# A change to a kernel

A Trainium2 kernel in raw Bass. Each change is traced through the code before it is run; then its result is given, and at the end why.

## The reference

~~~python
import jax, jax.numpy as jnp
from jax import lax
import numpy as np
D_MODEL = 1024
BATCH = 1
SEQ = 512
DEPTH = 2
N_MIXERS = 2
N_HEADS = 16
HEAD_DIM = D_MODEL // N_HEADS
Q_BLOCK = 128
SGU_CHUNK = 128
SGU_WIDTH = 2 * D_MODEL
SGU_GROUPS = 16
SGU_GROUP_DIM = SGU_WIDTH // SGU_GROUPS
FFN_HIDDEN = ((8 * D_MODEL // 3 + 255) // 256) * 256
N_ATTN_LAYERS = (DEPTH + 1) // 2
N_SGU_LAYERS = DEPTH // 2
NORM_EPS = 1e-6
LN_EPS = 1e-5
kernel_name = "fox_gmlp_interleaved_hybrid"
def rms_norm(x, w):
    xf = x.astype(jnp.float32)
    y = xf * lax.rsqrt(jnp.mean(xf * xf, axis=-1, keepdims=True) + NORM_EPS)
    return (y * w.astype(jnp.float32)).astype(x.dtype)
def forgetting_attention(h, w_in, b_f, w_out):
    B, S, _ = h.shape
    proj = h @ w_in
    q, k, v, f_logit = jnp.split(proj, [D_MODEL, 2 * D_MODEL, 3 * D_MODEL], axis=-1)
    q = q.reshape(B, S, N_HEADS, HEAD_DIM).transpose(0, 2, 1, 3)
    k = k.reshape(B, S, N_HEADS, HEAD_DIM).transpose(0, 2, 1, 3)
    v = v.reshape(B, S, N_HEADS, HEAD_DIM).transpose(0, 2, 1, 3)
    log_f = jax.nn.log_sigmoid((f_logit + b_f).astype(jnp.float32))
    c = jnp.cumsum(log_f, axis=1).transpose(0, 2, 1)
    n_blk = S // Q_BLOCK
    q_blk = q.reshape(B, N_HEADS, n_blk, Q_BLOCK, HEAD_DIM).transpose(2, 0, 1, 3, 4)
    c_blk = c.reshape(B, N_HEADS, n_blk, Q_BLOCK).transpose(2, 0, 1, 3)
    k_pos = jnp.arange(S)
    scale = HEAD_DIM ** -0.5
    def attend(args):
        qb, cb, start = args
        s = jnp.einsum('bhqd,bhkd->bhqk', qb, k, preferred_element_type=jnp.float32) * scale
        s = s + cb[..., :, None] - c[:, :, None, :]
        q_pos = start + jnp.arange(Q_BLOCK)
        s = jnp.where(k_pos[None, :] <= q_pos[:, None], s, -jnp.inf)
        p = jax.nn.softmax(s, axis=-1).astype(v.dtype)
        return jnp.einsum('bhqk,bhkd->bhqd', p, v)
    o = lax.map(attend, (q_blk, c_blk, jnp.arange(n_blk) * Q_BLOCK))
    o = o.transpose(1, 0, 3, 2, 4).reshape(B, S, D_MODEL)
    return o @ w_out
def spatial_gating_mixer(h, w_in, ln_g, ln_b, w_s, b_s, w_out):
    B, S, _ = h.shape
    z = jax.nn.gelu(h @ w_in, approximate=False)
    u, v = jnp.split(z, 2, axis=-1)
    vf = v.astype(jnp.float32)
    mu = jnp.mean(vf, axis=-1, keepdims=True)
    var = jnp.mean(jnp.square(vf - mu), axis=-1, keepdims=True)
    vn = ((vf - mu) * lax.rsqrt(var + LN_EPS) * ln_g.astype(jnp.float32)
          + ln_b.astype(jnp.float32)).astype(v.dtype)
    vc = vn.reshape(B, S // SGU_CHUNK, SGU_CHUNK, SGU_GROUPS, SGU_GROUP_DIM)
    w_causal = jnp.tril(w_s)
    mixed = jnp.einsum('gts,bcsgd->bctgd', w_causal, vc) + b_s.T[:, :, None]
    gated = u * mixed.reshape(B, S, SGU_WIDTH)
    return gated @ w_out
def swiglu_ffn(h, w_in, w_out):
    g, u = jnp.split(h @ w_in, 2, axis=-1)
    return (jax.nn.silu(g) * u) @ w_out
def setup_inputs(seed: int = 0) -> dict:
    key = jax.random.key(seed)
    ks = jax.random.split(key, 20)
    f32 = jnp.float32
    D = D_MODEL
    def nrm(k, shape, fan_in):
        return jax.random.normal(k, shape, f32) * (fan_in ** -0.5)
    def gain(k, shape):
        return 1.0 + 0.05 * jax.random.normal(k, shape, f32)
    x = jax.random.normal(ks[0], (BATCH, SEQ, D), f32)
    mixer_norm_w = gain(ks[1], (DEPTH, D))
    attn_w_in = nrm(ks[2], (N_ATTN_LAYERS, D, 3 * D + N_HEADS), D)
    attn_b_f = jax.random.uniform(ks[3], (N_ATTN_LAYERS, N_HEADS), f32, 1.0, 6.0)
    attn_w_out = nrm(ks[4], (N_ATTN_LAYERS, D, D), D)
    sgu_w_in = nrm(ks[5], (N_SGU_LAYERS, D, 2 * SGU_WIDTH), D)
    sgu_ln_g = gain(ks[6], (N_SGU_LAYERS, SGU_WIDTH))
    sgu_ln_b = 0.02 * jax.random.normal(ks[7], (N_SGU_LAYERS, SGU_WIDTH), f32)
    sgu_w_s = nrm(ks[8], (N_SGU_LAYERS, SGU_GROUPS, SGU_CHUNK, SGU_CHUNK), SGU_CHUNK)
    sgu_b_s = 1.0 + 0.1 * jax.random.normal(ks[9], (N_SGU_LAYERS, SGU_GROUPS, SGU_CHUNK), f32)
    sgu_w_out = nrm(ks[10], (N_SGU_LAYERS, SGU_WIDTH, D), SGU_WIDTH)
    ffn_norm_w = gain(ks[11], (DEPTH, D))
    ffn_w_in = nrm(ks[12], (DEPTH, D, 2 * FFN_HIDDEN), D)
    ffn_w_out = nrm(ks[13], (DEPTH, FFN_HIDDEN, D), FFN_HIDDEN)
    final_norm_w = gain(ks[14], (D,))
    return {"x": x, "mixer_norm_w": mixer_norm_w, "attn_w_in": attn_w_in,
            "attn_b_f": attn_b_f, "attn_w_out": attn_w_out, "sgu_w_in": sgu_w_in,
            "sgu_ln_g": sgu_ln_g, "sgu_ln_b": sgu_ln_b, "sgu_w_s": sgu_w_s,
            "sgu_b_s": sgu_b_s, "sgu_w_out": sgu_w_out, "ffn_norm_w": ffn_norm_w,
            "ffn_w_in": ffn_w_in, "ffn_w_out": ffn_w_out, "final_norm_w": final_norm_w}
def reference(x, mixer_norm_w, attn_w_in, attn_b_f, attn_w_out, sgu_w_in, sgu_ln_g,
              sgu_ln_b, sgu_w_s, sgu_b_s, sgu_w_out, ffn_norm_w, ffn_w_in, ffn_w_out,
              final_norm_w):
    for i in range(DEPTH):
        h = rms_norm(x, mixer_norm_w[i])
        j = i // N_MIXERS
        if i % N_MIXERS == 0:
            x = x + forgetting_attention(h, attn_w_in[j], attn_b_f[j], attn_w_out[j])
        else:
            x = x + spatial_gating_mixer(h, sgu_w_in[j], sgu_ln_g[j], sgu_ln_b[j],
                                         sgu_w_s[j], sgu_b_s[j], sgu_w_out[j])
        x = x + swiglu_ffn(rms_norm(x, ffn_norm_w[i]), ffn_w_in[i], ffn_w_out[i])
    return rms_norm(x, final_norm_w)
_drawn_inputs = setup_inputs
def setup_inputs(seed=0):
    import zlib
    import numpy as np
    out = dict(_drawn_inputs(seed))
    spreads = {}
    factors = {'sgu_ln_g': 3.29, 'sgu_ln_b': 8.0}
    for name, (base, spread) in spreads.items():
        noise = np.random.default_rng([zlib.crc32(name.encode()), seed]).standard_normal(out[name].shape)
        drawn = base * np.exp(spread * noise) if base else spread * noise
        out[name] = __import__('jax').numpy.asarray(drawn.astype(out[name].dtype))
    for name, factor in factors.items():
        out[name] = (out[name] * factor).astype(out[name].dtype)
    return out
~~~

## The kernel

This version passes the check below. Parts that the changes do not touch are left out, as marked.

~~~python
from contextlib import ExitStack
import concourse.bass as bass
from concourse import mybir
F32 = mybir.dt.float32
F32R = mybir.dt.float32r
ALU = mybir.AluOpType
ACT = mybir.ActivationFunctionType
P = 128
T = 512
D = 1024
KD = D // P
TT = T // P
H = 16
HD = D // H
PAIRS = H // 2
STEPS = 2 * TT
# ... lines 17 to 22 left out
KC = 8
NORM_EPS = 1e-6
# ... lines 25 to 28 left out
CHUNK0, TILE0 = {}, {}
_c = _t = 0
for _name, _chunks, _tiles in PHASES:
    CHUNK0[_name], TILE0[_name] = _c, _t
# ... lines 33 to 35 left out
RES0 = {"ao": 0, "out0": 8, "so": 16, "out1": 24}
# ... lines 37 to 65 left out
def wait_tile(eng, e, first_done, pair, w_used, chunk):
    if e == 0:
        eng.wait_ge(first_done, pair + 1)
    else:
        eng.wait_ge(w_used, chunk + 1)
def trunk_kernel(nc, x, mixer_norm_w, attn_w_in, attn_b_f, attn_w_out, sgu_w_in, sgu_ln_g, sgu_ln_b,
                 sgu_w_s, sgu_b_s, sgu_w_out, ffn_norm_w, ffn_w_in, ffn_w_out, final_norm_w, out):
    ctx = ExitStack()
    with ctx:
# ... lines 75 to 77 left out
        def place(name, shape, dt=F32):
            size = 4
# ... lines 80 to 97 left out
        sq = place("sq", [P, 2, T])
        sqsum = place("sqsum", [P, T])
        ident = place("ident", [P, P])
        ones = place("ones", [P, P])
        nw = place("nw", [P, 32])
        nw_rows = place("nw_rows", [32, P])
        rcol = place("rcol", [P, TT])
        cols = place("cols", [P, 4, TT])
# ... lines 106 to 108 left out
        xsq = place("xsq", [P, TT])
# ... lines 110 to 157 left out
        bank = [ctx.enter_context(nc.psum_tensor(f"bank{b}", [P, T], F32)) for b in range(8)]
        dense = bank[0:4]
        ps_s = bank[4:6]
        ps_t, ps_o = bank[6], bank[7]
        x_loaded = [sem(f"x_loaded{t}") for t in range(TT)]
        nw_loaded = sem("nw_loaded")
# ... lines 164 to 174 left out
        w_used = sem("w_used")
# ... lines 176 to 180 left out
        x_turned = sem("x_turned")
        nw_turned = sem("nw_turned")
        nw_ready = sem("nw_ready")
        x_done = sem("x_done")
        xh_done = sem("xh_done")
        xl_done = sem("xl_done")
        sq_done = sem("sq_done")
        sq_added = sem("sq_added")
        summed = sem("summed")
        mean_done = sem("mean_done")
# ... lines 191 to 229 left out
        y_copied = sem("y_copied")
# ... lines 231 to 236 left out
        w_view = {
            "v": attn_w_in[0].rearrange("(k p) n -> p k n", p=P),
            "qk": attn_w_in[0].rearrange("(k p) n -> p k n", p=P),
            "ao": attn_w_out[0].rearrange("(k p) n -> p k n", p=P),
# ... lines 241 to 243 left out
            "su": sgu_w_in[0].rearrange("(k p) n -> p k n", p=P),
            "so": sgu_w_out[0].rearrange("(k p) n -> p k n", p=P),
            "in1": ffn_w_in[1].rearrange("(k p) n -> p k n", p=P),
            "out1": ffn_w_out[1].rearrange("(k p) n -> p k n", p=P),
        }
        def apart(eng):
            eng.sem_inc(passed[eng.engine], 1)
        block = ctx.enter_context(nc.Block())
        @block.sync
# ... lines 253 to 260 stand in the diff
                    sp.dma_start(dst, src).then_inc(w_loaded[slot], 16)
            def whole(phase, slot, n, col, k0=0, ks=KC):
                h = ks // 2
                load(slot, n, [(raw[:, slot, 0:h, :], w_view[phase][:, k0:k0 + h, bass.ds(col, CW)]),
                               (raw[:, slot, h:ks, :], w_view[phase][:, k0 + h:k0 + ks, bass.ds(col, CW)])])
            for c in range(4):
                whole("v", c % 2, c, 2 * D + c * CW)
                if c == 1:
                    sp.wait_ge(wf_cleared, 1)
                    sp.dma_start(wf[:, :, 0:H], w_view["v"][:, :, 3 * D:3 * D + H]).then_inc(wf_loaded, 16)
                    sp.dma_start(bf[:, :], attn_b_f.rearrange("l (h a) -> (l h) a", a=1)).then_inc(wf_loaded, 16)
            def load_qk(p, slot):
                w = w_view["qk"]
                load(slot, CHUNK0["qk"] + p, [(raw[:, slot, :, 0:P], w[:, :, bass.ds(p * P, P)]),
                                              (raw[:, slot, :, P:CW], w[:, :, bass.ds(p * P + D, P)])])
            def load_c(p, slot):
                ge(sp, s_shifted, STEPS * (p - 1))
                sp.dma_start(c_bc[:, slot, :, :], c_dram[bass.ds(p * 2, 2), :].partition_broadcast(P))\
                    .then_inc(c_loaded[slot], 16)
            load_qk(0, 0)
            load_qk(1, 1)
            sp.wait_ge(c_ready, 1)
            sp.dma_start(c_dram, cT[:, :]).then_inc(c_stored, 16)
            sp.wait_ge(c_stored, 16)
# ... lines 285 to 317 left out
            sp.wait_ge(w_used, CHUNK0["sv"])
            sp.dma_start(ws[:, :, :], sgu_w_s[0].rearrange("g t s -> t g s")).then_inc(ws_loaded, 16)
            stream("sv", 4, columns("sv", GW), 1)
            def load_ln(c, slot):
                ge(sp, gated, 2 * (c - 1))
                for dst, src in ((gbc, sgu_ln_g[0:1, bass.ds(c * CW, CW)]), (bbc, sgu_ln_b[0:1, bass.ds(c * CW, CW)]),
                                 (sbc, sgu_b_s.rearrange("l g t -> l (g t)")[:, bass.ds(c * CW, CW)])):
                    sp.dma_start(dst[:, slot, :], src.partition_broadcast(P)).then_inc(ln_loaded[slot], 16)
# ... lines 326 to 335 left out
            for t in range(TT):
                sp.wait_ge((y_scaled_dve, y_scaled_act)[t % 2], t // 2 + 1)
                sp.dma_start(out[0, t * P:(t + 1) * P, :], y[:, t, :]).then_inc(stored, 16)
            sp.wait_ge(stored, 16 * TT)
        @block.gpsimd
        def _(pool):
            step = Count(pool_step)
            nc.gpsimd.memset(ones[:, :], 1.0).then_inc(consts, 1)
# ... lines 344 to 357 left out
            def add_square(r, slot):
                pool.wait_ge(sq_done, r + 1)
                ge(pool, sq_added, r)
                nc.gpsimd.tensor_tensor(sqsum[:, :], sqsum[:, :], sq[:, slot, :], ALU.add).then_inc(sq_added, 1)
# ... lines 362 to 368 left out
            def ffn(layer):
                with Loop(pool, 0, KF // 2) as i:
                    for b in range(2):
                        pool.wait_ge(silu_done, i * 2 + (layer * KF + b + 1))
                        nc.gpsimd.tensor_tensor(tmp[:, b, :], tmp[:, b, :], rms[:, :], ALU.mult).then_inc(gr_done, 1)
# ... lines 374 to 379 left out
            def gains(c, slot):
                pool.wait_ge(vc_done, (c + 1) * TT)
                pool.wait_ge(ln_loaded[slot], c * 24 + (48 - 24 * slot))
                for g in range(2):
# ... lines 384 to 389 left out
                    nc.gpsimd.tensor_tensor(v, v, bias, ALU.add).then_inc(vn_done, 1)
# ... lines 391 to 399 left out
        def _(act):
            def upper(slot, n, ks=KC, parts=1):
                for _ in upper_parts(slot, n, ks, parts):
                    pass
            def upper_parts(slot, n, ks=KC, parts=1):
                act.wait_ge(w_loaded[slot], n * 16 + (32 - 16 * slot))
                ge(act, w_used, n - 1)
                for q in range(parts):
                    k0, k1 = ks * q // parts, ks * (q + 1) // parts
                    ins = nc.scalar.activation(wh[:, slot, k0:k1, :], raw[:, slot, k0:k1, :], ACT.Copy)
# ... lines 410 to 412 left out
            def residual(name, k, slot, norm):
                r = k + RES0[name]
                act.wait_ge(tile_free, k + (TILE0[name] + 1))
                if norm < 4:
                    w = nw[:, bass.ds(k + NORM_ROW[norm], 1)]
                    nc.scalar.activation(xh[:, bass.ds(k, 1), :].rearrange("p a t -> p (a t)"),
                                         xT[:, bass.ds(k, 1), :].rearrange("p a t -> p (a t)"),
                                         ACT.Copy, scale=w).then_inc(xh_done, 1)
                ge(act, sq_added, r - 1)
                apart(act)
                nc.scalar.activation(sq[:, slot, :], xT[:, bass.ds(k, 1), :].rearrange("p a t -> p (a t)"),
                                     ACT.Square).then_inc(sq_done, 1)
            def norm_root(norm):
                act.wait_ge(mean_done, norm + 1)
                nc.scalar.activation(cols[:, 0, :], cols[:, 1, :], ACT.Sqrt).then_inc(std_done, 1)
# ... lines 428 to 433 stand in the diff
                if t > 0:
                    act.wait_ge(xsq_done, t)
# ... lines 436 to 449 stand in the diff
            act.wait_ge(wf_loaded, 32)
            nc.scalar.activation(wfh[:, :, :], wf[:, :, :], ACT.Copy).then_inc(wf_hi, 1)
            nc.scalar.activation(mask[:, :], mask32[:, :], ACT.Copy).then_inc(identr_done, 1)
            nc.scalar.activation(identr[:, :], ident[:, :], ACT.Copy).then_inc(identr_done, 1)
            upper(0, 2)
            upper(1, 3)
# ... lines 456 to 459 left out
            upper(0, 4)
            upper(1, 5)
            def exps(p, s, b):
                i, n = s % TT, (s % TT + 1) * P
                S0 = p * STEPS + s
# ... lines 465 to 468 left out
            def copy_turned(p, s):
                n = (s % TT + 1) * P
                S0 = p * STEPS + s
# ... lines 472 to 478 left out
            def attend(p, b, first, last):
                split = upper_parts(b, p + (CHUNK0["qk"] + 2), KC, TT)
                for s in range(STEPS):
# ... lines 482 to 486 left out
                    elif not first:
                        copy_turned(p - 1, STEPS - 1)
                    next(split, None)
                if last:
                    copy_turned(p, STEPS - 1)
                    out_upper(p)
            attend(0, 0, True, False)
            with Loop(act, 0, PAIRS // 2 - 1) as i:
                attend(i * 2 + 1, 1, False, False)
                attend(i * 2 + 2, 0, False, False)
            attend(PAIRS - 1, 1, False, True)
            def residual_pass(name, norm, cuts):
                per = 2 * len(cuts)
# ... lines 500 to 510 stand in the diff
                else:
                    with Loop(act, 0, 2) as i:
                        half(i)
            def ffn_in(name, layer, norm):
                norm_root(norm)
                norm_rows(norm)
                with Loop(act, 0, KF // 2) as j:
                    for e in range(2):
                        act.wait_ge(tile_free, j * 4 + (TILE0[name] + e + 1))
                        nc.scalar.activation(tmp[:, e, :], tmp[:, e, :], ACT.Silu).then_inc(silu_done, 1)
                    upper(0, j * 2 + (CHUNK0[name] + 2))
                    for e in range(2):
                        act.wait_ge(tile_free, j * 4 + (TILE0[name] + e + 3))
                        nc.scalar.activation(ah[:, bass.ds(j * 2 + e, 1), :].rearrange("p a t -> p (a t)"),
                                             tmp[:, 2 + e, :], ACT.Copy).then_inc(ah_done, 1)
                    upper(1, j * 2 + (CHUNK0[name] + 3))
            residual_pass("ao", 1, (8,))
# ... lines 528 to 534 stand in the diff
                        act.wait_ge(tile_free, i * 4 + (TILE0["sv"] + 2 * b + t // 2 + 1))
# ... lines 536 to 541 stand in the diff
                for b in range(2):
# ... lines 543 to 553 stand in the diff
                if n == 11:
                    nc.scalar.activation(cols[0:1, 2, 0:1], eps[0:1, 2:3], ACT.Sqrt)
                if n % 3 == 2:
                    for e in range(2):
                        k = n // 3 * 2 + e
                        residual("out1", k, e, 4)
                if n + 2 < 12:
                    upper(n % 2, CHUNK0["out1"] + n + 2, 6 if n % 3 == 0 else KC)
                if n == 0:
                    act.wait_ge(w_used, CHUNK0["out1"])
# ... lines 564 to 567 left out
            act.wait_ge(y_copied, KD)
# ... lines 569 to 571 left out
        def _(dve):
            step = Count(dve_step)
            def chained(ins):
                dve.wait_ge(dve_step, step.inc(ins))
            def tile_of(buf, k):
                return buf[:, bass.ds(k, 1), :].rearrange("p a t -> p (a t)")
            def lower_parts(slot, n, ks=KC, parts=1):
                dve.wait_ge(w_hi, n + 1)
                ge(dve, w_used, n - 1)
                for q in range(parts):
                    k0, k1 = ks * q // parts, ks * (q + 1) // parts
                    ins = nc.vector.tensor_tensor(wl[:, slot, k0:k1, :], raw[:, slot, k0:k1, :],
                                                  wh[:, slot, k0:k1, :].bitcast(F32), ALU.subtract)
# ... lines 585 to 587 left out
            def lower(slot, n, ks=KC):
                for _ in lower_parts(slot, n, ks):
                    pass
            def input_lower(r, k, norm):
                dve.wait_ge(xh_done, r + (KD + 1))
                nc.vector.scalar_tensor_tensor(out=tile_of(xl, k), in0=tile_of(xT, k),
                                               scalar=nw[:, bass.ds(k + NORM_ROW[norm], 1)],
                                               in1=tile_of(xh, k).bitcast(F32), op0=ALU.mult,
                                               op1=ALU.subtract).then_inc(xl_done, 1)
            def newton(out_, mean, root, r, t):
                chained(nc.vector.reciprocal(r, root))
                chained(nc.vector.tensor_tensor(t, r, r, ALU.mult))
                chained(nc.vector.tensor_tensor(t, t, mean, ALU.mult))
                chained(nc.vector.tensor_scalar(t, t, -0.5, 1.5, ALU.mult, ALU.add))
                return nc.vector.tensor_tensor(out_, r, t, ALU.mult)
            def norm_scale(norm):
                if norm > 0:
# ... lines 605 to 612 stand in the diff
            dve.wait_ge(consts, 6)
            dve.wait_ge(nw_turned, 1)
# ... lines 615 to 630 stand in the diff
                .then_inc(wf_lo, 1)
            def values(c, m):
                for t in range(TT):
                    if t % 2 == 0:
                        wait_tile(dve, t // 2, first_done, m // 2, w_used, c)
                    ins = nc.vector.tensor_scalar(V[:, t, c * CW:(c + 1) * CW],
                                                  dense[(m + t // 2) % 4][:, t % 2 * CW:(t % 2 + 1) * CW],
                                                  rcol[:, t:t + 1], None, ALU.mult)
                    if t % 2 == 1:
                        ins.then_inc(tile_free, 1)
            ones_row = ones[0:H, 0:1].broadcast_to([H, T])
            for c in range(4):
                values(c, TILE0["v"] + 2 * c)
                lower(c % 2, c + 2)
                if c == 1:
                    dve.wait_ge(f_done, 1)
                    dve.wait_ge(rms_done, 1)
                    chained(nc.vector.tensor_tensor(fz[:, :], ps_o[0:H, :], rms[0:H, :], ALU.mult))
                    chained(nc.vector.tensor_scalar(fz[:, :], fz[:, :], bf[:, 0:1], None, ALU.add))
                    nc.vector.scalar_tensor_tensor(out=fa[:, :], in0=fz[:, :], scalar=-1.0, in1=fz[:, :],
                                                   op0=ALU.mult, op1=ALU.max).then_inc(fz_done, 1)
                if c == 2:
                    dve.wait_ge(fe_done, 2)
                    chained(nc.vector.scalar_tensor_tensor(out=fz[:, :], in0=fz[:, :], scalar=0.0, in1=fa[:, :],
# ... lines 655 to 657 left out
            def queries(p, b):
                dve.wait_ge(first_done, p + (TILE0["qk"] // 2 + 1))
# ... lines 660 to 662 left out
            def keys(p, b):
                dve.wait_ge(w_used, p + (CHUNK0["qk"] + 1))
# ... lines 665 to 677 left out
            def normalised(p, a, b):
                dve.wait_ge(e_done, p * STEPS + (a + 1) * TT)
                chained(nc.vector.reciprocal(rinv[:, b, :], rsum[:, b, a * TT:(a + 1) * TT]))
                dve.wait_ge(pv_done, p * STEPS + (a + 1) * TT)
# ... lines 682 to 689 left out
            def attend(p, b, first, last):
                split = lower_parts(b, p + (CHUNK0["qk"] + 2), KC, TT)
                for s in range(STEPS):
# ... lines 693 to 697 left out
                    if s == 5 and not last:
# ... lines 699 to 703 left out
                if not last:
# ... lines 705 to 708 left out
            queries(0, 0)
            keys(0, 0)
            attend(0, 0, True, False)
            with Loop(dve, 0, PAIRS // 2 - 1, own=[(step, 4)]) as i:
# ... lines 713 to 724 stand in the diff
                    for n in range(per):
# ... lines 726 to 734 stand in the diff
                with Loop(dve, 0, KF // 2) as j:
                    for e in range(2):
                        wait_tile(dve, e, first_done, j * 2 + TILE0[name] // 2, w_used, j * 2 + CHUNK0[name])
                        nc.vector.tensor_tensor(tmp[:, e, :], dense[e][:, :], rms[:, :], ALU.mult)\
                            .then_inc(tile_free, 1)
                    lower(0, j * 2 + (CHUNK0[name] + 2))
                    for e in range(2):
                        wait_tile(dve, e, first_done, j * 2 + (TILE0[name] // 2 + 1), w_used,
                                  j * 2 + (CHUNK0[name] + 1))
                        dve.wait_ge(gr_done, j * 2 + (layer * KF + e + 1))
                        nc.vector.tensor_tensor(tmp[:, 2 + e, :], dense[2 + e][:, :], tmp[:, e, :], ALU.mult)\
# ... lines 746 to 751 left out
                    lower(1, j * 2 + (CHUNK0[name] + 3))
            residual_pass("ao", 1, (8,))
# ... lines 754 to 756 left out
            def gate_v(i, turned):
                for b in range(2):
                    for t in range(TT):
                        if t % 2 == 0:
                            wait_tile(dve, t // 2, first_done, i * 2 + (TILE0["sv"] // 2 + b), w_used,
# ... lines 762 to 788 left out
            chained(nc.vector.tensor_scalar(cols[:, 1, :], lncol[:, :, 1], LN_EPS, None, ALU.add))
            dve.wait_ge(lnstd_done, 1)
            chained(newton(rstd[:, :], cols[:, 1, :], cols[:, 0, :], cols[:, 2, :], cols[:, 3, :]))
            def centred(c):
                for t in range(TT):
                    v = vt[:, bass.ds(c * 2, 2), t, :]
                    nc.vector.tensor_scalar(v, v, lncol[:, t, 0:1], rstd[:, t:t + 1], ALU.subtract, ALU.mult)\
                        .then_inc(vc_done, 1)
            def gate(c, b, ahead):
                for e in range(2):
# ... lines 799 to 804 stand in the diff
                ge(dve, gl_done, c * 2)
                for e in range(2):
                    dve.wait_ge(mixed, c * 2 + (e + 1))
                    t = tmp[:, 2 + e, :].rearrange("p (c t) -> p c t", t=P)
                    nc.vector.tensor_tensor(t, ps_s[e].rearrange("p (c t) -> p c t", t=P),
                                            sbc[:, b, e * P:(e + 1) * P].unsqueeze(1).broadcast_to([P, TT, P]),
                                            ALU.add).then_inc(mix_read, 1)
                for e in range(2):
                    dve.wait_ge(mix_read, c * 2 + (e + 1))
                    dve.wait_ge(u_done, c * 2 + (e + 1))
                    nc.vector.tensor_tensor(tmp[:, 2 + e, :], tmp[:, 2 + e, :], tmp[:, e, :], ALU.mult)\
                        .then_inc(gated, 1)
                for e in range(2):
# ... lines 818 to 824 stand in the diff
            with Loop(dve, 1, 3) as i:
                gate(i * 2, 0, True)
                gate(i * 2 + 1, 1, True)
            gate(6, 0, True)
# ... lines 829 to 831 left out
            def result(k):
                dve.wait_ge(y_turned, k + 1)
                nc.vector.tensor_tensor(y[:, :, k * P:(k + 1) * P], bank[4 + k % 4].rearrange("p (t d) -> p t d", d=P),
                                        fw[:, k * P:(k + 1) * P].unsqueeze(1).broadcast_to([P, TT, P]), ALU.mult)\
                    .then_inc(y_copied, 1)
            for n in range(12):
                if n % 3 == 2:
                    if n == 5:
                        dve.wait_ge(fw_loaded, 16)
                    if n > 2:
                        for e in range(2):
# ... lines 843 to 849 stand in the diff
            result(KD - 1)
            norm_scale(4)
            dve.wait_ge(y_copied, KD)
            for t in (0, 2):
                nc.vector.tensor_scalar(y[:, t, :], y[:, t, :], rcol[:, t:t + 1], None, ALU.mult)\
                    .then_inc(y_scaled_dve, 1)
        @block.tensor
        def _(pe):
# ... lines 858 to 861 left out
            def w(slot, k, c0, c1):
                return wh[:, slot, k, c0:c1], wl[:, slot, k, c0:c1]
            def by_features(m, b, slot, e, ks, hi, lo, k0=0, first=True, last=True, ready=None):
                if first:
                    ge(pe, tile_free, m - 3)
                for k in range(ks):
                    if ready is not None:
                        pe.wait_ge(ready[0], ready[1] + k0 + k + 1)
                    ins = product(dense[b][:, :], w(slot, k, e * P, (e + 1) * P), (hi[:, k0 + k, :], lo[:, k0 + k, :]),
                                  first and k == 0, last and k == ks - 1)
# ... lines 872 to 879 stand in the diff
                        if ready is not None and t == 0:
                            pe.wait_ge(ready[0], ready[1] + k + 1)
                        ins = product(dense[b + t // 2][:, t % 2 * CW:(t % 2 + 1) * CW],
                                      (xh[:, k, t * P:(t + 1) * P], xl[:, k, t * P:(t + 1) * P]), w(slot, k, 0, CW),
                                      k == 0, k == KD - 1)
                    if t == 1:
                        ins.then_inc(first_done, 1)
                return ins
# ... lines 888 to 903 stand in the diff
                for t in range(TT):
                    ins = nc.tensor.matmul(ps_s[0][:, t * P:(t + 1) * P], rcol[:, t:t + 1].broadcast_to([P, P]),
                                           ident[:, :], start=True, stop=True)
                ins.then_inc(spread, 1)
            pe.wait_ge(consts, 6)
            pe.wait_ge(nw_loaded, 32)
            nc.tensor.transpose(bank[0][:, 0:32], nw_rows[:, :], ident[0:32, 0:32]).then_inc(nw_turned, 1)
            pe.wait_ge(nw_ready, 1)
            for t in range(TT):
                pe.wait_ge(x_loaded[t], 16)
                for k in range(KD):
                    ins = nc.tensor.transpose(bank[k][:, t * P:(t + 1) * P], x_tok[:, t, k * P:(k + 1) * P],
                                              ident[:, :])
                    if t == TT - 1:
# ... lines 918 to 926 stand in the diff
                    for k in range(KD):
                        ins = product(ps_o[:, :], (wfh[:, k, :], wfl[:, k, :]), (xh[:, k, :], xl[:, k, :]),
                                      k == 0, k == KD - 1)
                    ins.then_inc(f_done, 1)
            def qk_part(p, b, part):
                e, q = part // TT, part % TT
                m = p * 2 + (TILE0["qk"] + e)
                if part == 0:
                    chunk_ready(p + CHUNK0["qk"])
                if q == 0:
                    ge(pe, tile_free, m - 3)
                for k in range(2 * q, 2 * q + 2):
                    ins = product(dense[2 * b + e][:, :], w(b, k, e * P, (e + 1) * P), (xh[:, k, :], xl[:, k, :]),
                                  k == 0, k == KD - 1)
                if q == TT - 1:
                    ins.then_inc((first_done, w_used)[e], 1)
            def scores(p, s, b):
                a, i, n = s // TT, s % TT, (s % TT + 1) * P
                S0 = p * STEPS + s
                pe.wait_ge(tile_free, p * 2 + (TILE0["qk"] + 2))
                ge(pe, s_shifted, S0 - 1)
                r = slice(a * HD, (a + 1) * HD)
                nc.tensor.matmul(ps_s[s % 2][:, 0:n], qT[r, b, i * P:(i + 1) * P], kT[r, b, 0:n],
                                 start=True, stop=False, skip_group_check=True)
                nc.tensor.matmul(ps_s[s % 2][:, i * P:n], identr[:, :], mask[:, :],
                                 start=False, stop=True, skip_group_check=True).then_inc(s_done, 1)
# ... lines 953 to 961 left out
            def weigh(p, s):
                a, i = s // TT, s % TT
                S0 = p * STEPS + s
                pe.wait_ge(et_ready, S0 + 1)
                ge(pe, o_ready, p * 2 + a)
                for j in range(i + 1):
                    ins = nc.tensor.matmul(ps_o[:, s * HD:(s + 1) * HD], ET[:, s % 2, j * P:(j + 1) * P],
                                           V[:, j, bass.ds(p * P + a * HD, HD)], start=(j == 0), stop=(j == i))
                ins.then_inc(pv_done, 1)
# ... lines 971 to 976 left out
            def attend(p, b, first, last):
                for s in range(STEPS):
# ... lines 979 to 991 left out
                    elif not first:
                        turn(p - 1, STEPS - 1)
            def out_part(c, first, end):
                n = CHUNK0["ao"] + c
                for u in range(first, end):
                    k, e = u // 2, u % 2
                    if u == 0:
                        chunk_ready(n)
                    if k == 0:
                        ge(pe, tile_free, TILE0["ao"] + 2 * c + e - 3)
                    pe.wait_ge(ol_done, k + 1)
                    ins = product(dense[2 * c + e][:, :], w(c, k, e * P, (e + 1) * P), (oh[:, k, :], ol[:, k, :]),
                                  k == 0, k == KD - 1)
                    if k == KD - 1:
                        ins.then_inc((first_done, w_used)[e], 1)
            for part in range(STEPS):
                qk_part(0, 0, part)
            attend(0, 0, True, False)
            with Loop(pe, 0, PAIRS // 2 - 1) as i:
                attend(i * 2 + 1, 1, False, False)
                attend(i * 2 + 2, 0, False, False)
# ... lines 1013 to 1027 stand in the diff
                for b in range(2):
                    k0 = 0
                    for q, ks in enumerate(cuts):
                        chunk_ready(i * per + (CHUNK0[name] + n))
                        for e in range(2):
                            ins = by_features(i * 4 + (TILE0[name] + 2 * b + e), 2 * b + e, n % 2, e, ks, hi, lo, k0,
                                              q == 0, q == len(cuts) - 1, ready)
                        ins.then_inc(w_used, 1)
                        k0 += ks
                        n += 1
            def ffn_in_chunk(name, j, half, ready=None, between=None):
                chunk_ready(j * 2 + (CHUNK0[name] + half))
                for e in range(2):
                    if e == 1 and between:
                        between()
                    ins = by_features(j * 4 + (TILE0[name] + 2 * half + e), 2 * half + e, half, e, KC, xh, xl,
                                      ready=ready if e == 0 else None)
                ins.then_inc(w_used, 1)
            def ffn_in(name, norm):
                ffn_in_chunk(name, 0, 0, (xl_done, KD * norm), lambda: norm_sums(norm))
                norm_spread(norm)
# ... lines 1049 to 1056 left out
            def gate_v(c, b, ready=None):
                chunk_ready(c + CHUNK0["sv"])
                by_tokens(c * 2 + TILE0["sv"], 2 * b, b, ready).then_inc(w_used, 1)
# ... lines 1060 to 1075 left out
            def gate_u(c, b):
                chunk_ready(c + CHUNK0["su"])
                for e in range(2):
                    ins = by_features(c * 2 + (TILE0["su"] + e), 2 * b + e, b, e, KC, xh, xl)
                ins.then_inc(w_used, 1)
            def mix(c):
                for e in range(2):
                    pe.wait_ge(vn_done, c * 2 + (e + 1))
                    ge(pe, mix_read, c * 2 + (e - 1))
                    for t in range(TT):
# ... lines 1086 to 1095 stand in the diff
            def turn_back(k):
                pe.wait_ge(tile_free, TILE0["out1"] + k + 1)
                ge(pe, y_copied, k - 3)
                for t in range(TT):
                    ins = nc.tensor.transpose(bank[4 + k % 4][:, t * P:(t + 1) * P], xT[:, k, t * P:(t + 1) * P],
                                              ident[:, :])
                ins.then_inc(y_turned, 1)
            for i in range(2):
                for b in range(2):
                    k0 = 0
                    for q, ks in enumerate((8, 8, 6)):
                        n = 6 * i + 3 * b + q
                        chunk_ready(CHUNK0["out1"] + n)
                        for e in range(2):
                            k = 4 * i + 2 * b + e
                            ins = by_features(TILE0["out1"] + k, k % 4, n % 2, e, ks, ah, al, k0, q == 0, q == 2,
                                              (al_done, KF))
                            if e == 1:
                                ins.then_inc(w_used, 1)
                            if q == 1 and 4 * i + 2 * b >= 2:
# ... lines 1116 to 1123 stand in the diff
    import numpy as np
    import concourse.bacc as bacc
    from concourse.bass_utils import run_bass_kernel_spmd
    nc = bacc.Bacc("TRN2", target_bir_lowering=False, num_devices=1)
# ... lines 1128 to 1137 left out
~~~

## The check

Each version is built for the chip and then run in the instruction-level simulator with its race detector on. The run must end, and the outputs must be finite and agree with the reference within bounds. A version can fail by a data race, a semaphore race, a deadlock, NaN or inf, wrong values, a read of memory that it has not written, or a refusal by the build. The simulator fills memory that was never written with NaN and refuses most reads of bytes that still belong to an earlier tile.

## Change 1, to the kernel above

~~~diff
--- before.py
+++ after.py
@@ -253,8 +253,6 @@
         def _(sp):
             for t in range(TT):
                 sp.dma_start(x_tok[:, t, :], x[0, t * P:(t + 1) * P, :]).then_inc(x_loaded[t], 16)
-            sp.dma_start(nw_rows[0:16, :], mixer_norm_w.rearrange("i (k p) -> (i k) p", p=P)).then_inc(nw_loaded, 16)
-            sp.dma_start(nw_rows[16:32, :], ffn_norm_w.rearrange("i (k p) -> (i k) p", p=P)).then_inc(nw_loaded, 16)
             def load(slot, n, parts):
                 ge(sp, w_lo, n - 1)
                 for dst, src in parts:
@@ -428,6 +426,8 @@
             def norm_rows(n):
                 act.wait_ge(spread, n + 1)
                 nc.scalar.activation(rms[:, :], ps_s[0][:, :], ACT.Copy).then_inc(rms_done, 1)
+            act.dma_start(nw_rows[0:16, :], mixer_norm_w.rearrange("i (k p) -> (i k) p", p=P)).then_inc(nw_loaded, 16)
+            act.dma_start(nw_rows[16:32, :], ffn_norm_w.rearrange("i (k p) -> (i k) p", p=P)).then_inc(nw_loaded, 16)
             act.wait_ge(consts, 6)
             for t in range(TT):
                 act.wait_ge(x_loaded[t], 16)
@@ -436,14 +436,14 @@
                 nc.scalar.activation(tmp[:, 0:2, :].rearrange("p a t -> p (a t)"), x_tok[:, t, :], ACT.Square,
                                      accum_out=xsq[:, t:t + 1]).then_inc(xsq_done, 1)
             norm_root(0)
+            upper(0, 0)
             act.wait_ge(nw_ready, 1)
-            act.wait_ge(x_turned, KD)
             for k in range(KD):
+                act.wait_ge(x_turned, k + 1)
                 nc.scalar.activation(xh[:, k, :], bank[k][:, :], ACT.Copy, scale=nw[:, k:k + 1]).then_inc(xh_done, 1)
-                if k == 3:
-                    upper(0, 0)
-            upper(1, 1)
-            for k in range(2, KD):
+            for k in range(1, KD):
+                if k == 2:
+                    upper(1, 1)
                 act.wait_ge(xl_done, k + 1)
                 nc.scalar.activation(xT[:, k, :], bank[k][:, :], ACT.Copy).then_inc(x_done, 1)
             norm_rows(0)
@@ -500,11 +500,14 @@
                 def half(i):
                     for n in range(per):
                         if n % len(cuts) == len(cuts) - 1:
+                            if name == "ao":
+                                upper(n % 2, i * per + (CHUNK0[name] + n + 2))
                             for e in range(2):
                                 k = i * 4 + (n // len(cuts) * 2 + e)
                                 residual(name, k, e, norm)
                         size = cuts[(n + 2) % len(cuts)] if n + 2 < per else KC
-                        upper(n % 2, i * per + (CHUNK0[name] + n + 2), size)
+                        if name != "ao":
+                            upper(n % 2, i * per + (CHUNK0[name] + n + 2), size)
                 if RES0[name] == 0:
                     half(0)
                     half(1)
@@ -528,7 +531,6 @@
             ffn_in("in0", 0, 1)
             residual_pass("out0", 2, (8, 8, 6))
             norm_root(2)
-            norm_rows(2)
             with Loop(act, 0, 4) as i:
                 for b in range(2):
                     for t in range(TT):
@@ -536,6 +538,7 @@
                         v = vt[:, bass.ds(i * 4 + 2 * b, 2), t, :]
                         nc.scalar.activation(v, v, ACT.Gelu).then_inc(vg_done, 1)
                     upper(b, i * 2 + (CHUNK0["sv"] + b + 2))
+            norm_rows(2)
             act.wait_ge(var_ready, 1)
             nc.scalar.activation(cols[:, 0, :], lncol[:, :, 1], ACT.Sqrt, bias=eps[:, 1:2]).then_inc(lnstd_done, 1)
             with Loop(act, 0, 4) as i:
@@ -543,11 +546,11 @@
                     for e in range(2):
                         act.wait_ge(tile_free, i * 4 + (TILE0["su"] + 2 * b + e + 1))
                         nc.scalar.activation(tmp[:, e, :], tmp[:, e, :], ACT.Gelu).then_inc(u_done, 1)
+                    upper(b, i * 2 + (CHUNK0["su"] + b + 2))
                     for e in range(2):
                         act.wait_ge(gated, i * 4 + (2 * b + e + 1))
                         nc.scalar.activation(gh[:, bass.ds(i * 4 + (2 * b + e), 1), :].rearrange("p a t -> p (a t)"),
                                              tmp[:, 2 + e, :], ACT.Copy).then_inc(gh_done, 1)
-                    upper(b, i * 2 + (CHUNK0["su"] + b + 2))
             residual_pass("so", 3, (8, 8))
             ffn_in("in1", 1, 3)
             for n in range(12):
@@ -605,8 +608,14 @@
                     dve.wait_ge(summed, norm)
                 else:
                     dve.wait_ge(xsq_done, TT)
-                nc.vector.tensor_scalar(cols[:, 1, :], ps_s[1][:, 0:TT] if norm > 0 else xsq[:, :], 1.0 / D,
-                                        NORM_EPS, ALU.mult, ALU.add).then_inc(mean_done, 1)
+                ins = nc.vector.tensor_scalar(cols[:, 1, :], ps_s[1][:, 0:TT] if norm > 0 else xsq[:, :], 1.0 / D,
+                                              NORM_EPS, ALU.mult, ALU.add)
+                if norm == 4:
+                    chained(ins)
+                    dve.wait_ge(summed, 5)
+                    ins = nc.vector.scalar_tensor_tensor(out=cols[:, 1, :], in0=ps_s[0][:, 0:TT], scalar=1.0 / D,
+                                                         in1=cols[:, 1, :], op0=ALU.mult, op1=ALU.add)
+                ins.then_inc(mean_done, 1)
                 dve.wait_ge(std_done, norm + 1)
                 newton(rcol[:, :], cols[:, 1, :], cols[:, 0, :], cols[:, 2, :], cols[:, 3, :]).then_inc(r_done, 1)
                 dve.wait_ge(r_done, norm + 1)
@@ -615,16 +624,14 @@
             nc.vector.tensor_copy(nw[:, :], bank[0][:, 0:32]).then_inc(nw_ready, 1)
             dve.wait_ge(nw_ready, 1)
             norm_scale(0)
-            dve.wait_ge(x_turned, KD)
+            lower(0, 0)
             for k in range(KD):
                 dve.wait_ge(xh_done, k + 1)
-                if k < 2:
+                if k == 0:
                     nc.vector.tensor_copy(xT[:, k, :], bank[k][:, :])
                 nc.vector.scalar_tensor_tensor(out=xl[:, k, :], in0=bank[k][:, :], scalar=nw[:, k:k + 1],
                                                in1=xh[:, k, :].bitcast(F32), op0=ALU.mult,
                                                op1=ALU.subtract).then_inc(xl_done, 1)
-                if k == 3:
-                    lower(0, 0)
             lower(1, 1)
             dve.wait_ge(wf_hi, 1)
             nc.vector.tensor_tensor(wfl[:, :, :], wf[:, :, :], wfh[:, :, :].bitcast(F32), ALU.subtract)\
@@ -713,12 +720,10 @@
                 attend(i * 2 + 1, 1, False, False)
                 attend(i * 2 + 2, 0, False, False)
             attend(PAIRS - 1, 1, False, True)
-            def residual(name, k, e, bank_, pair, chunk, norm):
+            def gained(name, k, e, bank_, pair, chunk):
                 wait_tile(dve, e, first_done, pair + TILE0[name] // 2, w_used, chunk + CHUNK0[name])
                 nc.vector.tensor_tensor(tile_of(xT, k), tile_of(xT, k), dense[bank_][:, :], ALU.add)\
                     .then_inc(tile_free, 1)
-                if norm < 4:
-                    input_lower(k + RES0[name], k, norm)
             def residual_pass(name, norm, cuts):
                 per = 2 * len(cuts)
                 with Loop(dve, 0, 2) as i:
@@ -726,9 +731,14 @@
                         if n % len(cuts) == len(cuts) - 1:
                             for e in range(2):
                                 t = n // len(cuts) * 2 + e
-                                residual(name, i * 4 + t, e, t, i * 2 + t // 2, i * per + n, norm)
+                                gained(name, i * 4 + t, e, t, i * 2 + t // 2, i * per + n)
+                                if name != "ao":
+                                    input_lower(i * 4 + (t + RES0[name]), i * 4 + t, norm)
                         size = cuts[(n + 2) % len(cuts)] if n + 2 < per else KC
                         lower(n % 2, i * per + (CHUNK0[name] + n + 2), size)
+                        if name == "ao":
+                            for k in range(2 * n, 2 * n + 2):
+                                input_lower(i * 4 + (k + RES0[name]), i * 4 + k, norm)
             def ffn_in(name, layer, norm):
                 norm_scale(norm)
                 dve.wait_ge(rms_done, norm + 1)
@@ -799,6 +809,7 @@
                     wait_tile(dve, e, first_done, c + TILE0["su"] // 2, w_used, c + CHUNK0["su"])
                     nc.vector.tensor_tensor(tmp[:, e, :], dense[2 * b + e][:, :], rms[:, :], ALU.mult)\
                         .then_inc(tile_free, 1)
+                lower(b, c + (CHUNK0["su"] + 2))
                 if ahead:
                     centred(c + 1)
                 dve.wait_ge(ln_loaded[b], c * 24 + (48 - 24 * b))
@@ -818,7 +829,6 @@
                     dve.wait_ge(gh_done, c * 2 + (e + 1))
                     nc.vector.tensor_tensor(tile_of(gl, c * 2 + e), tmp[:, 2 + e, :],
                                             tile_of(gh, c * 2 + e).bitcast(F32), ALU.subtract).then_inc(gl_done, 1)
-                lower(b, c + (CHUNK0["su"] + 2))
             centred(0)
             gate(0, 0, True)
             gate(1, 1, True)
@@ -843,7 +853,7 @@
                             result(n // 3 * 2 - 2 + e)
                     for e in range(2):
                         k = n // 3 * 2 + e
-                        residual("out1", k, e, k % 4, k // 2, n, 4)
+                        gained("out1", k, e, k % 4, k // 2, n)
                 if n + 2 < 12:
                     lower(n % 2, CHUNK0["out1"] + n + 2, 6 if n % 3 == 0 else KC)
             result(KD - 2)
@@ -872,8 +882,10 @@
                 if last and e == 0:
                     ins.then_inc(first_done, 1)
                 return ins
-            def by_tokens(m, b, slot, ready=None):
+            def by_tokens(m, b, slot, ready=None, second=None):
                 for t in range(TT):
+                    if second and t == 2:
+                        pe.wait_ge(*second)
                     if t % 2 == 0:
                         ge(pe, tile_free, m + (t // 2 - 3))
                     for k in range(KD):
@@ -888,16 +900,10 @@
             def chunk_ready(n):
                 pe.wait_ge(w_lo, n + 1)
             def norm_sums(norm):
-                last = norm == 4
-                pe.wait_ge(sq_added, KD * norm - (1 if last else 0))
-                if last:
-                    pe.wait_ge(sq_done, KD * norm)
+                pe.wait_ge(sq_added, KD * norm)
                 for t in range(TT):
                     ins = nc.tensor.matmul(ps_s[1][:, t:t + 1], sqsum[:, t * P:(t + 1) * P], ones[:, 0:1],
-                                           start=True, stop=not last)
-                    if last:
-                        ins = nc.tensor.matmul(ps_s[1][:, t:t + 1], sq[:, 1, t * P:(t + 1) * P], ones[:, 0:1],
-                                               start=False, stop=True)
+                                           start=True, stop=True)
                 ins.then_inc(summed, 1)
             def norm_spread(norm):
                 pe.wait_ge(r_done, norm + 1)
@@ -918,9 +924,10 @@
                         ins.then_inc(x_turned, 1)
             for c in range(4):
                 chunk_ready(c)
-                by_tokens(TILE0["v"] + 2 * c, 2 * (c % 2), c % 2, (xl_done, 0) if c == 0 else None).then_inc(w_used, 1)
+                by_tokens(TILE0["v"] + 2 * c, 2 * (c % 2), c % 2, (xl_done, 0) if c == 0 else None,
+                          (x_done, 1) if c == 0 else None).then_inc(w_used, 1)
                 if c == 0:
-                    pe.wait_ge(x_done, KD - 2)
+                    pe.wait_ge(x_done, KD - 1)
                     norm_spread(0)
                 if c == 1:
                     pe.wait_ge(wf_lo, 1)
@@ -1013,15 +1020,15 @@
             attend(PAIRS - 1, 1, False, True)
             weigh(PAIRS - 1, STEPS - 3)
             turn(PAIRS - 1, STEPS - 1)
-            out_part(1, 0, 4)
+            out_part(1, 0, 2)
             weigh(PAIRS - 1, STEPS - 2)
+            out_part(1, 2, 4)
+            weigh(PAIRS - 1, STEPS - 1)
             out_part(1, 4, 6)
-            weigh(PAIRS - 1, STEPS - 1)
-            out_part(1, 6, 10)
             turn_out(PAIRS - 1, PAIRS * STEPS)
-            out_part(1, 10, 14)
+            out_part(1, 6, 8)
             out_part(0, 14, 16)
-            out_part(1, 14, 16)
+            out_part(1, 8, 16)
             def residual_pass(name, cuts, hi, lo, ready, i):
                 per = 2 * len(cuts)
                 n = 0
@@ -1086,10 +1093,12 @@
                         ins = nc.tensor.matmul(ps_s[e][:, t * P:(t + 1) * P], vt[:, c * 2 + e, t, :],
                                                wsT[:, c * 2 + e, :], start=True, stop=True)
                     ins.then_inc(mixed, 1)
+            gate_u(0, 0)
             pe.wait_ge(ws_ready, 4)
-            for c in range(8):
+            for c in range(1, 8):
                 gate_u(c, c % 2)
-                mix(c)
+                mix(c - 1)
+            mix(7)
             with Loop(pe, 0, 2) as i:
                 residual_pass("so", (8, 8), gh, gl, (gl_done, 0), i)
             ffn_in("in1", 3)
@@ -1116,8 +1125,15 @@
                                 turn_back(4 * i + 2 * b - 2 + e)
                         k0 += ks
             turn_back(KD - 2)
-            turn_back(KD - 1)
-            norm_sums(4)
+            pe.wait_ge(y_copied, KD - 2)
+            for last in range(2):
+                pe.wait_ge((sq_added, sq_done)[last], 4 * KD - (1, 0)[last])
+                for t in range(TT):
+                    squares = (sqsum[:, t * P:(t + 1) * P], sq[:, 1, t * P:(t + 1) * P])[last]
+                    ins = nc.tensor.matmul(ps_s[1 - last][:, t:t + 1], squares, ones[:, 0:1], start=True, stop=True)
+                ins.then_inc(summed, 1)
+                if last == 0:
+                    turn_back(KD - 1)
 _INPUTS = ["x", "mixer_norm_w", "attn_w_in", "attn_b_f", "attn_w_out", "sgu_w_in", "sgu_ln_g", "sgu_ln_b",
            "sgu_w_s", "sgu_b_s", "sgu_w_out", "ffn_norm_w", "ffn_w_in", "ffn_w_out", "final_norm_w"]
 def kernel(**inputs):
~~~

### Trace

1. The hunks, in order.
- SP: drops the two `nw_rows` loads.
- ACT: issues both loads before `consts`.
- ACT start: `upper(0, 0)` moves ahead of `nw_ready`. `x_turned` becomes per bank. ACT copies xT 1..7 (was 2..7), with `upper(1, 1)` at k == 2.
- ACT `residual_pass`: for "ao" only, `upper` precedes the residuals.
- ACT: `norm_rows(2)` moves behind the sv Gelu loop. In su, `upper` moves before the gh copies.
- DVE `norm_scale`: norm 4 adds bank 5 and bank 4 sums, with `summed` 4 then 5.
- DVE start: `x_turned` wait removed, xT copy only for k = 0, `lower(0, 0)` earlier.
- DVE: `residual` becomes `gained`. "ao" does `input_lower` after `lower`. In `gate`, `lower` moves up.
- PE: `by_tokens` gets `second`, `norm_sums` loses its last case, and the wait becomes `x_done` 7.
- PE: `out_part(1, ...)` is recut. `mix` runs one chunk behind `gate_u`. The final sums are split around `turn_back(7)`.

2. The loads. ACT can issue HWDGE DMAs. Both increments go to `nw_loaded`, and PE waits for 32, the full count of both. No partial count is used, and nothing stands before these DMAs on ACT that needs nw.

3. Start, reads of PSUM. PE increments `x_turned` on the last transpose of bank k, so ACT's `wait_ge(x_turned, k + 1)` covers bank k. MATMULs finish in program order, as the Trainium skill's TensorE page states. DVE waits `xh_done` k+1, which implies that same transpose. ACT then reads bank k again only after `xl_done` k+1, so the two never share a bank.

4. Do the v products overwrite a bank too early? At t = 0, k = 0, PE waits `xl_done` 1. The xh copy of bank 0 precedes it by `xh_done`, and DVE's xT[0] copy stands in front of the incrementing instruction in the strict DVE FIFO. Bank 1 is first written at t = 2. There `second` waits `x_done` 1, whose first increment is ACT's k = 1 copy; `xl_done` is 8 by then. Banks 2 and 3 come with c = 1, and bank 4 with `norm_spread(0)`, both after `x_done` 7. ACT makes exactly 7 increments (k = 1..7). The count agrees.

5. Is there a cycle at the start? DVE raises `nw_ready`, then runs `norm_scale(0)`, which needs `std_done` from ACT; ACT reaches that from `mean_done` 1, which DVE raises from xsq before that wait. ACT's `upper(0, 0)` then gives `w_hi` 1 to `lower(0, 0)`. ACT issues all xh copies, waits `xl_done` 2, copies bank 1, runs `upper(1, 1)` and goes on. DVE's `xl` loop needs only xh. None of these waits on PE's v chunk.

6. Does an early write land on bytes of `x_tok`? wh, wl and xh are now written while PE may still transpose `x_tok`. The placement lines are left out, so whether these buffers overlap is not shown. Raw loads already run without any wait for the transposes. This remains a risk.

7. "ao" on ACT and DVE, first trip: `upper(0, ao+2)` waits `w_used` ao+1, which PE reaches alone; then residuals 0 and 1. DVE: gained 0, 1; `lower` for ao+2; `input_lower` 0, 1 with `xh_done` 9, 10. Last trip (i = 1, n = 1): `upper` for ao+5 needs `w_used` ao+4. Tiles 6 and 7 need gained 2 and 3 plus `lower` of ao+3, both earlier on DVE. Indices i*4+k for k in 2n, 2n+1 cover 0..7 once. The order of `xl_done` increments is unchanged.

8. `out_part(1, ...)`: ranges 0-2, 2-4, 4-6, 6-8, 8-16 cover 16 units, so k = 0..7 for both tiles. Unit 15 of chunk 0 still completes before unit 15 of chunk 1, so `w_used` keeps its meaning. Each unit waits `ol_done` k+1. The early cuts ask for less than before.

9. `norm_rows(2)` late. Bank 4 holds the spread row for longer. `mix(0)` writes bank 4 only after `vn_done` 1, behind centring, behind `lnstd_done`, which ACT raises after `norm_rows(2)`. That closes the visible writer. The weight turns of w_s on PE and their banks are left out. If a DVE wait for `rms_done` 3 stood before the sv drains it would hang; the lines just before them are not shown.

10. su, one chunk behind. `gate_u(1)` before `mix(0)` needs `w_lo` su+2, which comes from the sv loop's last trip (sv+9 = su+1). `gate_u(2)` before `mix(1)` needs `w_lo` su+3 from `lower(0, su+2)` in gate(0), and tile_free of gate(0). The move of `lower` up is thus needed: gate(1) waits `mixed` behind `gate_u(2)`, whose weights were split in gate(0). For gate(6), `mix(6)` follows `gate_u(7)`, split in gate(5). `mix(7)` comes after the loop, so all 16 `mixed` increments remain.

11. Does ACT keep pace? After u Gelu of chunk 0, `upper(0, su+2)` needs `w_used` su+1, reached by `gate_u(0)`, and the raw load of su+2, for which `load` needs `w_lo` su+1. But SP also runs `load_ln(2)`, which waits `gated` 2, an increment after `lower` in gate(0). If SP issues `load_ln(2)` before the su+2 load, that is a cycle; with the weight load first it is none, since su+3 is needed only in gate(1), after `gated` 2. The SP loop is left out, so its order is undecided.

12. Is wh overwritten under PE? `ge(act, w_used, n - 1)` still guards the slot. ps_s in `mix` keeps its `mix_read` guard. gh copies still wait `gated`, and DVE's gl waits `gh_done`.

13. Final sums. `y_copied` 6 means results 0..5 are out of their banks: k = 4 used bank 4 and k = 5 used bank 5. DVE performs results 4 and 5 at n = 11, needing `turn_back` 4 and 5, which PE runs at q == 1 of the last pair. No cycle. last = 0 waits `sq_added` 31 and writes bank 5; `turn_back(7)` writes bank 7; last = 1 waits `sq_done` 32 and writes bank 4. The old code likewise took square 31 from sq slot 1. Each column is its own start/stop product, so no partial sum is lost.

14. `summed` runs 1, 2, 3 for norms 1..3, then 4 and 5. DVE waits `norm` = 4, reads bank 5 and adds epsilon once; after `chained` and `summed` 5 it adds bank 4 / D. The second instruction has one PSUM input and an SBUF `in1`, legal on VectorE, and the in-place output has the same pattern. `mean_done` rises once, to 5. PE then touches banks 7 and 4 while DVE reads 5, and DVE reads 4 only after its product.

15. Weighing. Every printed wait closes. The riskiest new access is PE's write of bank 1 in the first v chunk, closed by `pe.wait_ge(*second)` with `x_done` 1. Unseen are the aliasing of `x_tok`, SP's order of `load_ln` against the su loads, and the banks of the w_s turns. No printed line makes any of them fail, so a pass is the forecast, with a hang in su or an overlap at the start as the alternatives.

Verdict before the run: it passes the check (chance of passing: 79 in 100).

### Result

The version passed the check.

## Why change 1 passed

A near version gave wrong values:

~~~text
output 0 (1, 512, 1024): relative error 1.606e+00 (under 2e-2 is asked for); farthest at (0, 259, 487): 13.096911430358887 for 3.8855743408203125
~~~

From that version to this one:

~~~diff
--- before.py
+++ after.py
@@ -609,6 +609,12 @@
                 else:
                     dve.wait_ge(xsq_done, TT)
-                nc.vector.tensor_scalar(cols[:, 1, :], ps_s[1][:, 0:TT] if norm > 0 else xsq[:, :], 1.0 / D,
-                                        NORM_EPS, ALU.mult, ALU.add).then_inc(mean_done, 1)
+                ins = nc.vector.tensor_scalar(cols[:, 1, :], ps_s[1][:, 0:TT] if norm > 0 else xsq[:, :], 1.0 / D,
+                                              NORM_EPS, ALU.mult, ALU.add)
+                if norm == 4:
+                    chained(ins)
+                    dve.wait_ge(summed, 5)
+                    ins = nc.vector.scalar_tensor_tensor(out=cols[:, 1, :], in0=ps_s[0][:, 0:TT], scalar=1.0 / D,
+                                                         in1=cols[:, 1, :], op0=ALU.mult, op1=ALU.add)
+                ins.then_inc(mean_done, 1)
                 dve.wait_ge(std_done, norm + 1)
                 newton(rcol[:, :], cols[:, 1, :], cols[:, 0, :], cols[:, 2, :], cols[:, 3, :]).then_inc(r_done, 1)
@@ -1124,10 +1130,9 @@
                 pe.wait_ge((sq_added, sq_done)[last], 4 * KD - (1, 0)[last])
                 for t in range(TT):
-                    ins = nc.tensor.matmul(ps_s[1][:, t:t + 1], (sqsum[:, t * P:(t + 1) * P],
-                                                                 sq[:, 1, t * P:(t + 1) * P])[last],
-                                           ones[:, 0:1], start=not last, stop=bool(last), skip_group_check=True)
+                    squares = (sqsum[:, t * P:(t + 1) * P], sq[:, 1, t * P:(t + 1) * P])[last]
+                    ins = nc.tensor.matmul(ps_s[1 - last][:, t:t + 1], squares, ones[:, 0:1], start=True, stop=True)
+                ins.then_inc(summed, 1)
                 if last == 0:
                     turn_back(KD - 1)
-            ins.then_inc(summed, 1)
 _INPUTS = ["x", "mixer_norm_w", "attn_w_in", "attn_b_f", "attn_w_out", "sgu_w_in", "sgu_ln_g", "sgu_ln_b",
            "sgu_w_s", "sgu_b_s", "sgu_w_out", "ffn_norm_w", "ffn_w_in", "ffn_w_out", "final_norm_w"]
~~~

The place that could most easily have broken is the last norm's sum, now split around `turn_back(KD - 1)`. The near version kept both halves in `ps_s[1]`. It ran four matmuls with `start=not last`, one per column t, and later four more with `start` false.

The rule is on the skill's PSUM page: a matmul that opens a group clears the written-bits of the whole 2 KiB bank in the quadrants it writes, and a matmul without that flag overwrites where the bit is clear. After the fourth start only column 3 keeps its bits. So columns 0 to 2 lose the sum of this norm's first seven squared tiles (the 31 in the wait counts the adds of all four residual passes) and hold only `sq[:, 1, ...]`, one feature tile of eight. Their mean is about an eighth of the true one, so the output grows by roughly the root of 8, about 2.8.

The message fits: token 259 lies in t = 2, and 13.097 for 3.886 is a factor of 3.37.

The passing version writes `ps_s[1 - last]` with `start=True, stop=True`, and DVE adds the two banks after `dve.wait_ge(summed, 5)`. `pe.wait_ge(y_copied, KD - 2)` has freed banks 4 and 5. The kernel before the change also accumulated in one bank, but paired both matmuls of a column, with no other start between them.

On a chip. No chip run of this version is shown, and a pass in the simulator leaves that open.

The trace in hindsight. Step 13 decided it: "Each column is its own start/stop product, so no partial sum is lost". It does not state the bank-wide clearing that makes this necessary. Step 14 has one false detail: "PE then touches banks 7 and 4 while DVE reads 5". `result(KD - 1)` stands before `norm_scale(4)` on DVE and waits for `y_turned` 8, so bank 7 is finished by then and only bank 4 can still be written. Step 10 also draws a false conclusion: "The move of `lower` up is thus needed". At its old place, at the end of gate(0), `lower(0, su+2)` would still precede gate(1), and gate(0) itself waits only for `mix(0)`, behind `gate_u(1)`, whose weights the sv loop split. The recounted figures of steps 4, 7, 8, 10 and 11 hold. Steps 6, 9 and 11 rested on left-out lines: the placement of `x_tok`, whether DVE waits on `rms_done` 3 before the sv drains, the w_s turns, and SP's order of `load_ln`. The result settles these for the simulator only.

To carry over. When a PSUM accumulation over several columns of one bank is split in time, list every start in that bank between a column's first and last matmul. Any such start that touches the column's quadrants clears that column's written-bits: give `start` only to the first matmul in that bank and quadrant, pair both matmuls of a column, or, as here, give the later half its own bank and an explicit add.
